# A change to a kernel

A Trainium2 kernel in raw Bass. Each change is traced through the code before it is run; then its result is given, and at the end why.

## The inputs

From the reference program:

~~~python
D_MODEL = 1024
BATCH = 1
SEQ = 256
DEPTH = 1
EPS = 1e-6
CHUNK = 64
GLA_HEADS = 4
GLA_DK = 128
GLA_DV = 256
GLA_QK = GLA_HEADS * GLA_DK
GLA_V = GLA_HEADS * GLA_DV
GLA_GATE_RANK = 16
GLA_GATE_TEMP = 16.0
RET_HEADS = 4
RET_DK = 256
RET_DV = 512
RET_QK = RET_HEADS * RET_DK
RET_V = RET_HEADS * RET_DV
ROPE_BASE = 10000.0
IN_SPLITS = (GLA_QK, GLA_QK, GLA_V, GLA_V, GLA_GATE_RANK, RET_QK, RET_QK, RET_V, RET_V, D_MODEL, D_MODEL)
D_IN = sum(IN_SPLITS)
N_GROUPS = 4
EXPERTS_PER_GROUP = 8
N_EXPERTS = N_GROUPS * EXPERTS_PER_GROUP
TOP_K_IN_GROUP = 2
EXPERT_HIDDEN = 512
EXPERT_BLOCK = 128
DEPTH_2 = 2
N_MIXERS = 2
N_HGRN_LAYERS = (DEPTH_2 + 1) // 2
N_MLA_LAYERS = DEPTH_2 // 2
RMS_EPS = 1e-6
HGRN_EXPAND = 128
HGRN_HEADS = D_MODEL // HGRN_EXPAND
HGRN_VDIM = D_MODEL // HGRN_HEADS
HGRN_CHUNK = 64
MLA_HEADS = D_MODEL // 128
MLA_NOPE = 128
MLA_ROPE = 64
MLA_QK_HEAD = MLA_NOPE + MLA_ROPE
MLA_V_HEAD = 128
MLA_Q_LORA = D_MODEL // 4
ROPE_THETA = 10000.0
def setup_inputs(seed=0):
    out = dict(first_inputs(seed))
    for name, value in second_inputs(seed + 1).items():
        if name != "x":
            out[name + "_2"] = value
    return out
def setup_inputs(seed=0):
    import zlib
    import numpy as np
    out = dict(_drawn_inputs(seed))
    spreads = {}
    factors = {'gla_norm_w': 2.866,
     'router_group_b': 2.753,
     'router_expert_b': 3.168,
     'norm_mix_2': 3.07,
     'norm_ffn_2': 2.961,
     'hgrn_out_norm_2': 4.305,
     'mla_q_a_norm_2': 8.0,
     'mla_kv_a_norm_2': 8.0,
     'mla_q_norm_2': 8.0,
     'mla_k_norm_2': 8.0,
     'ffn_conv_b_2': 5.889}
    for name, (base, spread) in spreads.items():
        noise = np.random.default_rng([zlib.crc32(name.encode()), seed]).standard_normal(out[name].shape)
        drawn = base * np.exp(spread * noise) if base else spread * noise
        out[name] = __import__('jax').numpy.asarray(drawn.astype(out[name].dtype))
    for name, factor in factors.items():
        out[name] = (out[name] * factor).astype(out[name].dtype)
    return out
~~~

## The kernel

This version passes the check below. Parts that the changes do not touch are left out, as marked.

~~~python
from contextlib import ExitStack
import numpy as np
import concourse.bass as bass
from concourse import mybir
F32 = mybir.dt.float32
F32R = mybir.dt.float32r
I32 = mybir.dt.int32
U32 = mybir.dt.uint32
U8 = mybir.dt.uint8
ALU = mybir.AluOpType
ACT = mybir.ActivationFunctionType
AX = mybir.AxisListType
P = 128
T = 256
D = 1024
# ... lines 16 to 22 left out
NE = 32
CAP = 32
# ... lines 25 to 32 left out
NPRM = _at
CCOL = {}
# ... lines 35 to 38 left out
    CCOL[_name], CWIDTH[_name] = _at, _n
    _at += _n
NCST = _at
# ... lines 42 to 45 left out
    def inc(self, *key, by=1):
        self.n += by
        self.value[key] = self.n
        return self.sem, by
    def mark(self, *key):
        self.value[key] = self.n
    def got(self, *key):
        return self.sem, self.value.get(key)
# ... lines 54 to 56 left out
    def wait_ge(self, sem, value):
        if self.passed.get(sem.name, 0) < value:
            self.passed[sem.name] = value
            self.engine.wait_ge(sem, value)
# ... lines 61 to 95 left out
    def wait_ge(self, sem, value):
        pass
    def then_inc(self, sem, value):
        return self
# ... lines 100 to 104 left out
        self.ap, self.taken = ap, []
# ... lines 106 to 109 left out
    for _ in range(n):
        yield
def program(nc, io, out):
    with ExitStack() as ctx:
        signals = []
        def new(name):
            signals.append(Signal(ctx.enter_context(nc.semaphore(name))))
            return signals[-1]
        banks_ps = [ctx.enter_context(nc.psum_tensor(f"bank{i}", [P, 512], F32)) for i in range(8)]
        build = layout(nc, io, out, new, banks_ps)
        quiet = Rehearsal()
        before, fallback, after = build(quiet, quiet, quiet, quiet, quiet)
# ... lines 122 to 127 left out
        before, fallback, after = build(*engines)
# ... lines 129 to 131 left out
        with nc.If(most > CAP):
            fallback()
        nc.end_ifs()
        for e, k in zip(engines, kept):
# ... lines 136 to 142 stand in the diff
        return nc.alloc_sbuf_tensor_at(f"{name}_{made[0]}", list(shape), dt, offset=offset)
    class Room:
        def __init__(self, place, limit):
            self.place, self.limit = place, limit
        def skip(self, nbytes):
            o = self.place
            self.place += (nbytes + 31) // 32 * 32
            assert self.place <= self.limit, (self.place, self.limit)
            return o
        def new(self, shape, dt=F32, name="t"):
            return at(self.skip(int(np.prod(shape[1:])) * (1 if dt is U8 else 4)), shape, dt, name)
    fixed = Room(base, top)
    H = fixed.new([P, 2, D], F32, "H")
    xh_at = fixed.place
# ... lines 157 to 162 left out
    prm, cst = fixed.new([P, NPRM], F32, "prm"), fixed.new([P, NCST], F32, "cst")
# ... lines 164 to 166 left out
    region = fixed.place
# ... lines 168 to 171 left out
    def C(name, p=P):
        return cst[0:p, CCOL[name]:CCOL[name] + CWIDTH[name]]
    def PR(name, i, n=1):
        return prm[:, PCOL[name] + i:PCOL[name] + i + n]
    ident = C("ident")
    tiles, units = [], []
    def cols(K, src, c0, n=256):
# ... lines 179 to 209 left out
    for o, n, cut in ((o_rv, 8, halves_k), (o_rg, 8, halves_c), (o_ma, 4, halves_c), (o_mb, 4, halves_c)):
# ... lines 211 to 219 left out
    N1, TILES1 = len(units), len(tiles)
# ... lines 221 to 243 left out
    for c0, n in ((256, 256), (512, 64), (0, 256)):
# ... lines 245 to 262 left out
    gla_at = m.place
    gq, gk, gv = m.new([P, 4 * T]), m.new([P, 4 * T]), m.new([P, 2, D])
    sig_at = m.place
# ... lines 266 to 275 left out
    RH, RL = at(rv_at, [P, 16, T], F32R, "RH"), at(gla_at, [P, 16, T], F32R, "RL")
# ... lines 277 to 279 left out
    tmp2 = at(m.place, [P, 4, T], F32, "tmp2")
# ... lines 281 to 283 left out
    rows, rows2, vm = m.new([8, T]), m.new([8, T]), m.new([P, 2, 16])
    gup, gd = at(rg_at, [16, 512], F32, "gup"), at(rg_at + 2048, [16, T], F32, "gd")
# ... lines 286 to 315 stand in the diff
    fx = at(us_at + 8 * 8192, [P, 8, T], F32, "fx")
    fh, ft = at(us_at + 9 * 8192, [P, 4, T], F32, "fh"), at(us_at + 9 * 8192 + 4096, [P, T], F32, "ft")
    f_slots = [n for n, o in enumerate(where) if us_at + 16384 <= o < us_at + 10 * 8192]
    w_items = []
    for e in range(NE + 1):
        w_items += [(e, 0, 0), (e, 1, 0), (e, 0, 1), (e, 1, 1)] if e < NE else []
        w_items += [(e - 1, 2, 0), (e - 1, 2, 1)] if e else []
# ... lines 323 to 329 stand in the diff
    slot_end = {s: max(n for n in range(NW) if w_slot[n] == s) for s in range(NS)}
    BRANCH = 13
    N_BRANCH = w_old.index(at_item[BRANCH, 1, 1]) + 1
    again = [max(n for n in range(N_BRANCH) if w_slot[n] == i) for i in f_slots]
    def w_view(n):
        s = wslot[w_slot[n]]
# ... lines 336 to 338 left out
    def w_source(n):
        e, j, half = w_items[n]
        if j < 2:
            return (wg, wu)[j][e, 512 * half:512 * half + 512, :].rearrange("(p four) c -> p (four c)", p=P, four=4)
        return wd[e, 256 * half:256 * half + 256, :].rearrange("(p two) c -> p (two c)", p=P, two=2)
    def w_used(n):
        e, j, half = w_items[n]
        return ("gu", e, half) if j < 2 else ("dn", e, half)
    m = Room(region, end2)
    OH2, OL2 = m.new([P, 8, T], F32R, "OH2"), m.new([P, 8, T], F32R, "OL2")
# ... lines 349 to 355 stand in the diff
    trigs = at(tr_end, [P, 2, 4, 2, 32], F32, "trigs")
    tr_at = tr_end - 2048
    ang2, cos2, sin2, n1 = (at(tr_at + 256 * i, [P, 2, 32], F32, "ang") for i in range(4))
    ni2 = at(tr_at + 1024, [P, 2, 32], I32, "ni")
    posi, posf2 = at(tr_at + 1280, [P, 2], I32, "posi"), at(tr_at + 1312, [P, 2], F32, "posf")
# ... lines 361 to 371 left out
    CH, CL = m.new([P, 4, T], F32R), m.new([P, 4, T], F32R)
# ... lines 373 to 381 left out
    WH, WL, WU = new("w_hi_made"), new("w_lo_made"), new("w_unit_used")
# ... lines 383 to 386 left out
    MIX, GLA, RET, ANG, LB = (Trio(new, n) for n in ("mix", "gla", "ret", "angles", "lower_bound"))
    ROUTE, MOE, FALL = Trio(new, "route"), Trio(new, "experts"), Trio(new, "fallback")
# ... lines 389 to 393 left out
    def build(pe, dve, act, sp, pool):
        bank = [Bank(b) for b in banks_ps]
        b_ = [b.ap for b in bank]
        at_hi, at_lo, at_tile, at_warm = [0], [0], [0], [0]
        def sp_tile():
            j = at_tile[0]
            at_tile[0] += 1
            dst, src, _ = tiles[j]
            if j >= TILES1 + 2 or 2 <= j < TILES1:
                sp.wait_ge(*WH.got(tiles[j - 2][2]))
                sp.wait_ge(*WL.got(tiles[j - 2][2]))
            elif j >= TILES1:
                sp.wait_ge(*MOE.pe.got(*w_used(slot_end[W_RAW[j % 2]])))
            sp.dma_start(dst, src).then_inc(*RAW[j % 2].inc(j, by=16))
        def act_split(upto):
            while at_hi[0] < min(upto, len(units)):
                u = at_hi[0]
                at_hi[0] += 1
                t, v = units[u]
                act.wait_ge(*RAW[t % 2].got(t))
                if u >= N1 + 6 or 4 <= u < N1:
                    act.wait_ge(*WU.got(u - (4 if u < N1 else 6)))
                elif u >= N1 + 4:
                    act.wait_ge(*MOE.pe.got("dn", NE - 1, 1))
                elif u >= N1:
                    act.wait_ge(*MOE.pe.got(*w_used(slot_end[W_HI[(u - N1) // 2]])))
                act.activation(hi_of(u), v, ACT.Copy).then_inc(*WH.inc(u))
# ... lines 421 to 460 left out
        def pe_tile(u, n, b, kt, xh, xl, ready, taken, sides=(), half=False):
# ... lines 462 to 477 left out
        def pe_wide(u, b, kt, n, xh, xl, ready, taken, sides=()):
# ... lines 479 to 496 left out
        def act_warm(func):
            n = at_warm[0]
            at_warm[0] += 1
            act.wait_ge(*EPSV.got("eps"))
            if n:
                act.wait_ge(*WARM.got(n - 1))
            act.activation(warmed[:, 0:1], epst[:, 0:1], func).then_inc(*WARM.inc(n))
        def act_norm(i, xs, wname, w0, after, between=None):
# ... lines 505 to 514 left out
        def act_norm_out(i, xs, src, wname, w0, between=None):
            S = NORM
            for c in range(4):
                act.activation(xs[:, 1, 256 * c:256 * c + 256], src[:, 1, 256 * c:256 * c + 256], ACT.Copy,
                               scale=st[:, 1:2]).then_inc(*S.act.inc(i, "x", c))
# ... lines 520 to 522 left out
            for kk in range(0, 8, 2):
                act.wait_ge(*S.pe.got(i, "t", kk))
                for j in range(2):
                    act.activation(XH[:, kk + j, :], b_[kk // 2][:, j * T:(j + 1) * T], ACT.Copy,
                                   scale=PR(wname, w0 + kk + j)).then_inc(*S.act.inc(i, "h", kk + j))
        def dve_norm(i, xs, wname, w0, after, between=None):
# ... lines 529 to 588 left out
        def pe_scores(X, nh, lv, kl, ql, of_level):
            for h0 in range(0, nh, 2):
# ... lines 591 to 593 left out
                for g in range(4):
                    c0 = (2 * h0 + g) * P
# ... lines 596 to 724 left out
        def act_rstd(X, n, src, sq, width, row, b, after, hold=()):
# ... lines 726 to 973 left out
        def sp_before():
            sp.dma_start(H[:, :, :], io["x"].rearrange("b (t p) d -> p (b t) d", p=P)).then_inc(*LD["x"].inc(by=16))
            sp.dma_start(cst[:, :], io["cst"]).then_inc(*LD["cst"].inc(by=16))
            sp_tile()
            sp.dma_start(prm[:, :], io["prm"]).then_inc(*LD["prm"].inc(by=16))
            sp.dma_start(gup[:, :], io["gla_gk_up"].rearrange("l r c -> (l r) c")).then_inc(*LD["gup"].inc(by=16))
            sp.dma_start(pos[:, :], io["positions"].to_broadcast([P, T])).then_inc(*LD["pos"].inc(by=16))
            sp_tile()
# ... lines 982 to 1016 stand in the diff
                sp.wait_ge(*MOE.pe.got(*w_used(w_old[n])))
            sp.dma_start(w_place(n), w_source(n)).then_inc(*WS[w_slot[n]].inc(n, by=16))
# ... lines 1019 to 1078 left out
        def act_mixer():
# ... lines 1080 to 1085 left out
            def keep(t, dst, func, name, i, scale=1.0):
                act.wait_ge(*WU.got(2 * t))
                act.activation(dst[:, 2 * i:2 * i + 2, :], b_[t % 4][:, :].rearrange("p (j n) -> p j n", j=2), func,
                               scale=scale).then_inc(*MIX.act.inc(name, i))
# ... lines 1090 to 1107 left out
            for i in range(8):
                act_wide(2 * t - 1, 2, sides)
                act.wait_ge(*WU.got(2 * t))
                for t_ in range(2):
                    act.activation(rv[:, t_, 256 * i:256 * i + 256], b_[t % 4][:, t_ * 256:t_ * 256 + 256], ACT.Copy,
                                   accum_out=vm[:, t_, i:i + 1]).then_inc(*MIX.act.inc("rv", i, t_))
# ... lines 1114 to 1121 left out
                    act.wait_ge(*GLA.dve.got("OL", 3))
                    keep(t, dst, ACT.Sigmoid, name, i)
                    t += 1
# ... lines 1125 to 1147 stand in the diff
            dve.memset(epst[:, :], EPS).then_inc(*EPSV.inc("eps"))
            dve_norm(0, xs1, "norm_mix_w", 0, [(LD["x"], ())], lambda: dve_split(1))
            dve_tile(0, 1, 2)
            sides = [dve_gla(), dve_angles()]
            def rotary(t, dst, name, h):
                x1, x2 = b_[t % 4][:, 0:T], b_[t % 4][:, T:2 * T]
                dve.wait_ge(*WU.got(2 * t))
# ... lines 1155 to 1193 left out
            for i in range(8):
                dve_split(re_unit(t, i) + 3)
                dve.wait_ge(*WU.got(re_unit(t, i)))
# ... lines 1197 to 1205 left out
            dve.wait_ge(*RET.act.got("RH", 3))
            dve.wait_ge(*RET.dve.got("RL", 3))
            dve.tensor_tensor(rw[:, :, :], rwv, gain, ALU.mult).then_inc(*ROUTE.dve.inc("rw"))
            dve.memset(g8[:, :, :], -3e38).then_inc(*ROUTE.dve.inc("g8"))
            for i in range(4):
                dve_split(min(2 * t - 1 + 4, N1))
                dve.wait_ge(*WU.got(2 * t))
                n, new_h = (256, b_[t % 4].rearrange("p (t n) -> p t n", t=2)) if i < 3 else (128, b_[t % 4].rearrange("p (t n) -> p t n", t=2))
                for c in range(256 // n):
                    hs = H[:, :, 256 * i + n * c:256 * i + n * c + n]
# ... lines 1216 to 1225 stand in the diff
            for s, key in b.taken:
                pe.wait_ge(*s.got(*key))
            pe.wait_ge(*LD["cst"].got())
            for j in range(2):
                k = 2 * i + j
                pe.wait_ge(*MIX.dve.got("half" if (i, j) == (3, 0) else "H", i))
                for t in range(2):
                    done = pe.transpose(b.ap[:, j * T + t * P:j * T + t * P + P], H[:, t, k * P:(k + 1) * P], ident)
            done.then_inc(*ROUTE.pe.inc("turned", i))
            b.taken = [(ROUTE.act, ("XT", i))]
        def pe_logits(i):
# ... lines 1237 to 1240 left out
            pe.wait_ge(*ROUTE.dve.got("rw"))
            pe.wait_ge(*ROUTE.act.got("XT", i))
# ... lines 1243 to 1245 left out
            if i == 3:
                done.then_inc(*ROUTE.pe.inc("logits"))
                bank[6].taken = bank[7].taken = [(ROUTE.dve, ("lg", 1))]
        def pe_route():
# ... lines 1250 to 1255 left out
            pe.wait_ge(*ROUTE.act.got("tri"))
            pe.wait_ge(*ROUTE.dve.got("chosen"))
            ltri, ones = tri[:, 0:P], tri[:, P:2 * P]
            pe.matmul(b.ap[:, 0:NE], ltri, chosen[:, 0, :], start=True, stop=True)
            pe.matmul(b.ap[:, NE:2 * NE], ones, chosen[:, 0, :], start=True, stop=False)
            pe.matmul(b.ap[:, NE:2 * NE], ltri, chosen[:, 1, :], start=False, stop=True).then_inc(*ROUTE.pe.inc("ranks"))
# ... lines 1262 to 1265 left out
            pe.matmul(b.ap[:, 0:NE], ones, chosen[:, 0, :], start=True, stop=False)
            pe.matmul(b.ap[:, 0:NE], ones, chosen[:, 1, :], start=False, stop=True).then_inc(*ROUTE.pe.inc("counts"))
            b.taken = [(ROUTE.dve, ("most",))]
# ... lines 1269 to 1275 stand in the diff
            act.activation(XT[:, 2 * i:2 * i + 2, :], b_[4 + i % 2].rearrange("p (j n) -> p j n", j=2), ACT.Copy).then_inc(*ROUTE.act.inc("XT", i))
        def act_route():
            R = ROUTE.act
            act_squares(3, [0])
            act_turned(3)
            act.wait_ge(*ROUTE.dve.got("sum"))
            act.wait_ge(*EPSV.got("eps"))
            act.activation(st[:, 32:34], st[:, 48:50], ACT.Sqrt, bias=epst[:, 0:1], scale=1.0 / D).then_inc(*R.inc("root"))
            act.wait_ge(*ROUTE.dve.got("rstd"))
            act.wait_ge(*WU.got(N1 - 1))
            for q in range(2):
                for t in range(2):
                    part = slice(512 * q, 512 * q + 512)
                    act.activation(uP[:, t, part].rearrange("t (four p) -> t four p", four=4),
                                   H[:, t, part].rearrange("t (p four) -> t four p", four=4), ACT.Copy,
                                   scale=st[:, t:t + 1]).then_inc(*R.inc("uP", q, t))
            act_warm(ACT.Exp)
            act.wait_ge(*ROUTE.dve.got("-max"))
            for i in range(2):
# ... lines 1295 to 1313 stand in the diff
            dve.tensor_reduce(st[:, 48:50], st[:, 40:48].rearrange("p (t i) -> p t i", t=2), AX.X, ALU.add).then_inc(*R.inc("sum"))
            dve.wait_ge(*ROUTE.act.got("root"))
            dve.reciprocal(st[:, 0:2], st[:, 32:34]).then_inc(*R.inc("rstd"))
            dve.wait_ge(*R.got("rstd"))
            dve.wait_ge(*ROUTE.pe.got("logits"))
# ... lines 1319 to 1349 left out
            iota = C("iota")[:, 0:NE].rearrange("p (a n) -> p a n", a=1).to_broadcast([P, 2, NE])
# ... lines 1351 to 1353 left out
            dve.tensor_tensor(chosen[:, :, :], mt[:, :, :], oh[:, :, :], ALU.add).then_inc(*R.inc("chosen"))
            dve.tensor_tensor(wk[:, :, 2:3], e8[:, :, 1:2], e8[:, :, 0:1], ALU.subtract).then_inc(*R.inc("second-first"))
            dve.wait_ge(*R.got("chosen"))
            dve.wait_ge(*ROUTE.pe.got("ranks"))
            rk3 = b_[2][:, 0:2 * NE].rearrange("p (a n) -> p a n", a=2)
            dve.scalar_tensor_tensor(rk_[:, :, :], rk3, 1.0, chosen[:, :, :], ALU.add, ALU.mult).then_inc(*R.inc("rank"))
            one_hot(0)
            one_hot(1)
            dve.wait_ge(*ROUTE.pe.got("counts"))
# ... lines 1363 to 1365 left out
            dve.wait_ge(*ROUTE.act.got("ratio"))
            dve.tensor_scalar(wk[:, :, 4:5], wk[:, :, 3:4], 1.0, None, ALU.add).then_inc(*R.inc("w1"))
            dve.wait_ge(*R.got("w1"))
            dve.tensor_tensor(wk[:, :, 4:5], wk[:, :, 4:5], wk[:, :, 1:2], ALU.mult).then_inc(*R.inc("w2"))
            dve.wait_ge(*R.got("w2"))
            dve.reciprocal(wk[:, :, 5:6], wk[:, :, 4:5]).then_inc(*R.inc("w3"))
            dve.wait_ge(*R.got("w3"))
            dve.tensor_tensor(wk[:, :, 6:7], wk[:, :, 5:6], wk[:, :, 3:4], ALU.mult).then_inc(*R.inc("w4"))
            dve.tensor_tensor(wt[:, :, :], oh[:, :, :], wk[:, :, 5:6].to_broadcast([P, 2, NE]), ALU.mult).then_inc(*R.inc("wt1"))
            dve.wait_ge(*R.got("wt1"))
            dve.tensor_tensor(em[:, :, :], mt[:, :, :], wk[:, :, 6:7].to_broadcast([P, 2, NE]), ALU.mult).then_inc(*R.inc("wt2"))
            dve.wait_ge(*R.got("wt2"))
# ... lines 1378 to 1421 stand in the diff
                    if k == 3:
                        mid()
                b.taken = [(M.dve, ("hid", e))]
            def weights_of(p_):
# ... lines 1426 to 1432 stand in the diff
                b.taken = [(M.act, ("sw", p_))]
            def turn_hid(e):
                b = bank[2]
                for s, key in b.taken:
                    pe.wait_ge(*s.got(*key))
                pe.wait_ge(*M.dve.got("hid", e))
# ... lines 1439 to 1443 left out
            def down(e):
# ... lines 1445 to 1447 left out
                pe.wait_ge(*M.dve.got("hidT", e))
                for c in range(4):
                    n = at_item[e, 2, c // 2]
                    pe.wait_ge(*WS[w_slot[n]].got(n))
                    for j in range(4):
                        done = pe.matmul(b.ap[32 * j:32 * j + 32, 0:256], hidT[e % 2][:, c % 2, c // 2, :],
                                         w_view(n)[:, c % 2, 256 * j:256 * j + 256], start=(c == 0), stop=(c == 3))
                    if c % 2:
# ... lines 1456 to 1462 stand in the diff
                for t_ in range(2):
                    for j in range(2):
# ... lines 1465 to 1487 stand in the diff
                if e >= 1:
                    down(e - 1)
            turn_hid(NE - 1)
            down(NE - 1)
            combine(NE // 4 - 1)
            yield
# ... lines 1494 to 1520 stand in the diff
                act.wait_ge(*M.pe.got("gu", e, 1))
                act.activation(sg[64:128, :], b_[e % 2][0:64, 0:256], ACT.Silu).then_inc(*M.act.inc("sg", e))
                if e == BRANCH:
                    yield
                if e == NE - 1:
                    act_warm(ACT.Sqrt)
                if e >= 1:
                    down(e - 1)
            down(NE - 1)
# ... lines 1530 to 1544 stand in the diff
                dve.wait_ge(*M.pe.got("turned", e))
# ... lines 1546 to 1557 stand in the diff
                        n = 2 * t_ + j
                        hs = H[:, t_, 512 * j:512 * j + 512]
                        if p_:
                            dve.wait_ge(*M.dve.got("H", p_ - 1, n))
                        dve.wait_ge(*M.pe.got("sum", p_, n))
                        dve.tensor_tensor(hs, hs, b_[c_bank(p_, n)][:, :], ALU.add).then_inc(*M.dve.inc("H", p_, n))
                        if last:
                            dve.wait_ge(*LD["wrow"].got())
                            dve.wait_ge(*M.dve.got("H", p_, n))
                            dve.tensor_tensor(gained[:, t_, 512 * j:512 * j + 512], hs, wrow[:, 512 * j:512 * j + 512],
                                              ALU.mult).then_inc(*last.dve.inc("G", t_, j))
            dve.wait_ge(*ROUTE.act.got("uP", 1, 1))
# ... lines 1570 to 1579 stand in the diff
                dve.tensor_tensor(hid[e % 2][:, :], sg[64:128, :], b_[e % 2][64:128, 0:256], ALU.mult).then_inc(*M.dve.inc("hid", e))
                if e == BRANCH:
# ... lines 1582 to 1590 left out
        def sp_fallback():
            F = FALL
            sp.wait_ge(*MOE.dve.got("hid", BRANCH))
            for n in again:
                sp.wait_ge(*WS[w_slot[n]].got(n))
            for e in range(NE):
                for j, (w, kk) in enumerate(((wg, 8), (wu, 8), (wd, 4))):
                    if e:
                        sp.wait_ge(*(F.pe.got("gu", e - 1, 3) if j < 2 else F.pe.got("dn", e - 1, 3)))
# ... lines 1600 to 1700 left out
            dve.tensor_tensor(st[:, 30:32], st[:, 8:12:2], st[:, 9:12:2], ALU.add).then_inc(*S.dve.inc("sum"))
# ... lines 1702 to 1705 left out
        def act_first_out():
# ... lines 1707 to 1711 left out
            for t in range(2):
                act.wait_ge(*NORM.dve.got(3, "x", 3))
                act.activation(H[:, t, :], gained[:, t, :], ACT.Copy, scale=st[:, 4 + t:5 + t]).then_inc(*S.act.inc("H", t))
# ... lines 1715 to 1730 left out
            pool.memset(QE_[:, :], 0.0).then_inc(*CLEAR.inc("Q"))
            pool.memset(KE_[:, :], 0.0).then_inc(*CLEAR.inc("K"))
# ... lines 1733 to 1739 stand in the diff
            sp.wait_ge(*HG.dve.got("H", 3))
            sp.dma_start(posi[:, :], io["pos2"]).then_inc(*LD["pos2"].inc(by=16))
            while at_tile[0] < len(tiles):
                sp_tile()
# ... lines 1744 to 1882 left out
                dve.tensor_tensor(hs, hs, b_[i].rearrange("p (t n) -> p t n", t=2), ALU.add).then_inc(*HG.dve.inc("H", i))
# ... lines 1884 to 2006 left out
                    dve.tensor_tensor(hs, hs, b_[4 + 2 * t + c][:, :], ALU.add).then_inc(*F.dve.inc("H", t, c))
# ... lines 2008 to 2127 left out
        def act_mla(after):
# ... lines 2129 to 2135 left out
            def latent_norm(j):
                act.wait_ge(*X.dve.got("sq", sq_latent(j, 1)))
                act.activation(cs2[:, 8 + 2 * j:10 + 2 * j], cs2[:, 2 * j:2 * j + 2], ACT.Sqrt, bias=epst[:, 0:1],
                               scale=1.0 / 256).then_inc(*X.act.inc("croot", j))
                act.wait_ge(*X.dve.got("crstd", j))
                act.activation(cn[:, 1, 256 * j:256 * j + 256], cc[:, 1, 256 * j:256 * j + 256], ACT.Copy,
                               scale=cs2[:, 13 + 2 * j:14 + 2 * j]).then_inc(*X.act.inc("cn", j))
            def turn_latent(j):
                act.wait_ge(*X.pe.got("cT", j))
                for k in range(2):
                    act.activation(CH[:, 2 * j + k, :], b_[T_BANK[j]][:, k * T:(k + 1) * T], ACT.Copy,
                                   scale=PR(("q_a", "kv_a")[j], k)).then_inc(*X.act.inc("CH", j, k))
# ... lines 2148 to 2162 left out
            def k_scale(i):
                act.wait_ge(*X.dve.got("ksum", i))
                act.activation(rr[:, 1, :, 4 * i:4 * i + 4], ss[:, 1, :, 4 * i:4 * i + 4], ACT.Sqrt, bias=epst[:, 0:1],
                               scale=1.0 / 192).then_inc(*X.act.inc("kroot", i))
# ... lines 2167 to 2174 left out
            def q_scale(i):
                act.wait_ge(*X.dve.got("sq", sq_heads("q", i, 1, 1) + 1))
                act.activation(rr[:, 0, :, 4 * i:4 * i + 4], ss[:, 0, :, 4 * i:4 * i + 4], ACT.Sqrt, bias=epst[:, 0:1],
                               scale=1.0 / 192).then_inc(*X.act.inc("qroot", i))
# ... lines 2179 to 2231 left out
        def dve_mla(after):
# ... lines 2233 to 2308 left out
            def score(h):
                s, m, mx, parts = ps[h % 3], C("maskb"), 4 * h, ((0, P), (P, 384))
# ... lines 2311 to 2357 left out
                dve.tensor_tensor(hs, hs, b_[i].rearrange("p (t n) -> p t n", t=2), ALU.add).then_inc(*X.dve.inc("H", i))
# ... lines 2359 to 2402 left out
def constants():
# ... lines 2404 to 2417 left out
    cst = np.concatenate([np.asarray(c[n], np.float32) for n in CCOL], 1)
# ... lines 2419 to 2434 left out
def kernel(**inputs):
# ... lines 2436 to 2442 left out
    parts = {"norm_mix_w": columns(g["norm_mix_w"]), "norm_ffn_w": columns(g["norm_ffn_w"]),
# ... lines 2444 to 2450 left out
    arrays = {n: np.ascontiguousarray(g[n]) for n in INS}
    arrays["prm"] = np.ascontiguousarray(np.concatenate([parts[n] for n in PCOL], 1))
# ... lines 2453 to 2459 stand in the diff
        io[n] = nc.dram_tensor(f"in_{n}_dram", a.shape, mybir.dt.from_np(a.dtype), kind="ExternalInput").ap()
    out = nc.dram_tensor("out_0_dram", (1, T, D), F32, kind="ExternalOutput").ap()
# ... lines 2462 to 2464 left out
~~~

## The check

Each version is built for the chip and then run in the instruction-level simulator with its race detector on. The run must end, and the outputs must be finite and agree with the reference within bounds. A version can fail by a data race, a semaphore race, a deadlock, NaN or inf, wrong values, a read of memory that it has not written, or a refusal by the build. The simulator fills memory that was never written with NaN and refuses most reads of bytes that still belong to an earlier tile.

## Change 1, to the kernel above

~~~diff
--- before.py
+++ after.py
@@ -136,7 +136,7 @@
             e.passed = k
         after()
 def layout(nc, io, out, new, banks_ps):
-    base, top = 16512, nc.sbuf_usable_end
+    low, base, top = 1152, 16512, nc.sbuf_usable_end
     made = [0]
     def at(offset, shape, dt=F32, name="t"):
         made[0] += 1
@@ -286,30 +286,29 @@
     xs1 = at(rv_at, [P, 2, D], F32, "xs")
     pos, posf = at(rv_at + 12288, [P, T], I32, "pos"), at(rv_at + 13312, [P, T], F32, "posf")
     wide = at(region, [P, len(LEVELS), P], F32, "wide")
-    m = Room(region, sig_at)
-    uP = m.new([P, 2, D], F32, "uP")
-    xg_at = m.place
-    xg = [m.new([P, 8, 4 * CAP], F32, "xg") for _ in range(2)]
-    wrow = at(xg_at, [P, D], F32, "wrow")
-    squared = at(m.place, [P, 2, 4, 256], F32, "squared")
-    outp = [m.new([P, D], F32, "outp") for _ in range(2)]
-    hq = [m.new([P, 2, 4, CAP], F32, "hq") for _ in range(2)]
-    sw = [m.new([P, T], F32, "sw") for _ in range(2)]
+    m = Room(region, gla_at)
+    uP, outp = m.new([P, 2, D], F32, "uP"), m.new([P, D], F32, "outp")
+    xg = [m.new([P, 8, 2 * CAP], F32, "xg") for _ in range(2)]
+    wrow = at(region, [P, D], F32, "wrow")
+    m = Room(low + 8192, base)
+    squared = at(m.place, [P, 7, 256], F32, "squared")
+    hq, sw = [m.new([P, 2, 2, CAP], F32, "hq") for _ in range(2)], m.new([P, T], F32, "sw")
     gw = [m.new([P, 2, 4, CAP], F32, "gw") for _ in range(2)]
-    hid = [m.new([2 * CAP, 256], F32, "hid") for _ in range(2)]
+    sg, hid = m.new([P, 256], F32, "sg"), [m.new([2 * CAP, 256], F32, "hid") for _ in range(2)]
     m = Room(sig_at + 11 * 8192, top)
-    sg, hidT = m.new([P, 256], F32, "sg"), [m.new([P, 2, 2, CAP], F32, "hidT") for _ in range(2)]
+    hidT = [m.new([P, 2, 2, CAP], F32, "hidT") for _ in range(2)]
     rw, tri = m.new([P, 8, 36], F32, "rw"), m.new([P, 2 * P], F32R, "tri")
-    chosen = m.new([P, 2, NE], F32R, "chosen")
+    chosen, squared7 = m.new([P, 2, NE], F32R, "chosen"), m.new([P, 256], F32, "squared")
     lg, em, wt, mt, rk_, rest = (m.new([P, 2, n]) for n in (36, NE, NE, NE, NE, NE))
     g8, gi, e8, ei, eif, oh, p4, wk = (m.new([P, 2, 8], F32), m.new([P, 2, 8], U32), m.new([P, 2, 8]),
                                        m.new([P, 2, 8], U32), m.new([P, 2, 8]), m.new([P, 2, NE]), m.new([P, 2, 8]),
                                        m.new([P, 2, 16]))
     XT = at(xh_at, [P, 8, T], F32, "XT")
     us_at = sig_at
-    where = [us_at + 8192 * i for i in (2, 3, 4, 8, 9, 10)] + [xh_at + 8192] + [us_at + 8192 * i for i in (5, 6, 7, 0, 1)]
+    where = [low] + [us_at + 8192 * i for i in (2, 3, 4, 8, 9, 10)] + [xh_at + 8192]
+    where += [us_at + 8192 * i for i in (5, 6, 7)] + [gla_at, gla_at + 8192] + [us_at + 8192 * i for i in (0, 1)]
     where += [raw_at + 8192, raw_at] + [split_at + 8192 * i for i in (1, 3, 0, 2)] + [xh_at]
-    W_RAW, W_HI, W_LO = (13, 12), (16, 14), (17, 15)
+    W_RAW, W_HI, W_LO = (16, 15), (19, 17), (20, 18)
     wslot = [at(o, [P, 2048], F32, "wu") for o in where]
     wg, wu, wd = (io[n].rearrange("l e k c -> (l e) k c") for n in ("expert_w_gate", "expert_w_up", "expert_w_down"))
     wbuf = [at(us_at + 16384 + 16384 * i, [P, 4096], F32, "wf") for i in range(3)]
@@ -323,7 +322,7 @@
     NW, NS = len(w_items), len(wslot)
     w_slot, w_old = list(range(NS)), [None] * NS
     for n in range(NW):
-        if len(w_slot) < NW and not (NW - len(w_slot) <= 13 and 12 <= w_slot[n] < 18):
+        if len(w_slot) < NW and not (NW - len(w_slot) <= 13 and 15 <= w_slot[n] < 21):
             w_slot.append(w_slot[n])
             w_old.append(n)
     at_item = {item: n for n, item in enumerate(w_items)}
@@ -349,7 +348,7 @@
     q_, k_, c_ = m.new([P, 8, T]), m.new([P, 8, T]), m.new([P, 8 * T])
     E_, QE_, KE_ = m.new([P, 8 * T]), m.new([P, 8 * T]), m.new([P, 8 * T])
     xs3 = at(m.place, [P, 2, D], F32, "xs3")
-    gained = at(region, [P, 2, D], F32, "gained")
+    gained = at(gla_at, [P, 2, D], F32, "gained")
     v_, g_, S_, o_ = m.new([P, 2, D]), m.new([P, 8, T]), m.new([P, 8, 3, P]), m.new([P, 8, T])
     tmps, rowss = [m.new([P, 4, T]) for _ in range(2)], [m.new([8, T]) for _ in range(2)]
     tr_end = end2 - 2048
@@ -982,35 +981,39 @@
             sp.dma_start(wide[:, :, :], io["msk"].rearrange("p (l i) -> p l i", i=P)).then_inc(*LD["msk"].inc(by=16))
             sp.dma_start(Sr[:, :, :, :], io["dec"].rearrange("p (h a i) -> p h a i", h=4, a=3)).then_inc(*LD["dec"].inc(by=16))
             while at_tile[0] < 49:
+                if at_tile[0] == 40:
+                    sp_weights(0)
                 sp_tile()
             sp.wait_ge(*GLA.act.got("OH", 3))
             sp.wait_ge(*GLA.dve.got("OL", 3))
             sp.wait_ge(*RET.act.got("RH", 3))
             sp.wait_ge(*RET.dve.got("RL", 3))
-            for n in range(7):
-                if n == 6:
+            for n in range(1, 8):
+                if n == 7:
                     sp.wait_ge(*WU.got(2 * 44))
                 sp_weights(n)
                 sp_tile()
             while at_tile[0] < TILES1 - 1:
                 sp_tile()
             sp.wait_ge(*WU.got(2 * 56))
-            for n in range(7, 10):
+            sp_weights(8)
+            sp_weights(9)
+            sp_tile()
+            for n in range(10, 13):
                 sp_weights(n)
-            sp_tile()
             sp.wait_ge(*MIX.act.got("OH", 7))
             sp.wait_ge(*MIX.dve.got("OL", 7))
-            sp_weights(10)
-            sp_weights(11)
-            for n in (12, 13):
-                sp.wait_ge(*WH.got(tiles[TILES1 - 14 + n][2]))
-                sp.wait_ge(*WL.got(tiles[TILES1 - 14 + n][2]))
+            sp_weights(13)
+            sp_weights(14)
+            for n in (15, 16):
+                sp.wait_ge(*WH.got(tiles[TILES1 - 17 + n][2]))
+                sp.wait_ge(*WL.got(tiles[TILES1 - 17 + n][2]))
                 sp_weights(n)
-            for n in range(14, 18):
-                sp.wait_ge(*WU.got(N1 - (2 if n < 16 else 1)))
+            for n in range(17, 21):
+                sp.wait_ge(*WU.got(N1 - (2 if n < 19 else 1)))
                 sp_weights(n)
             sp.wait_ge(*ROUTE.pe.got("logits"))
-            for n in range(18, N_BRANCH):
+            for n in range(21, N_BRANCH):
                 sp_weights(n)
         def sp_weights(n):
             if w_old[n] is not None:
@@ -1125,23 +1128,22 @@
             for i in range(4):
                 act_tile(2 * t - 1, 2, 2, sides)
                 t += 1
+            act.wait_ge(*RET.act.got("RH", 3))
+            act.wait_ge(*RET.dve.got("RL", 3))
+            act.activation(tri[:, :], cst[:, CCOL["ltri"]:CCOL["ltri"] + 2 * P], ACT.Copy).then_inc(*ROUTE.act.inc("tri"))
+            act_warm(ACT.Sqrt)
             for i in range(8):
                 act_split(re_unit(t, i) + 3)
                 act.wait_ge(*MIX.dve.got("merged", i))
                 act.wait_ge(*WU.got(96))
                 act.activation(OH[:, i, :], sig_a[:, i, :], ACT.Copy).then_inc(*MIX.act.inc("OH", i))
                 t += 1
-            act_split(2 * t + 1)
-            act.wait_ge(*RET.act.got("RH", 3))
-            act.wait_ge(*RET.dve.got("RL", 3))
-            act.activation(tri[:, :], cst[:, CCOL["ltri"]:CCOL["ltri"] + 2 * P], ACT.Copy).then_inc(*ROUTE.act.inc("tri"))
-            act_warm(ACT.Sqrt)
             for i in range(4):
                 act_split(min(2 * t - 1 + 4, N1))
+                if i >= 2:
+                    act_turned(i - 2)
                 if i >= 1:
                     act_squares(i - 1, range(2))
-                if i >= 2:
-                    act_turned(i - 2)
                 t += 1
             act_turned(2)
         def dve_mixer():
@@ -1216,10 +1218,10 @@
                     done = dve.tensor_tensor(hs, hs, new_h[:, :, n * c:n * c + n], ALU.add)
                     done.then_inc(*MIX.dve.inc("half" if n * c + n < 256 else "H", i))
                 t += 1
-        X_ORDER = [(0, 0), (0, 1), (0, 2), (0, 3)] + [(e // 4 + 1, e % 4) for e in range(NE - 4)]
+        X_ORDER = [(0, 0), (0, 1)] + [(e // 2 + 1, e % 2) for e in range(NE - 2)]
         x_bank = {key: 6 + n % 2 for n, key in enumerate(X_ORDER)}
         def c_bank(p_, j=None):
-            n = (5 * p_ - 4 if p_ else 0) if j is None else 5 * p_ + 2 + j
+            n = 5 * p_ if j is None else 5 * p_ + 1 + j
             return 4 + n % 2
         def pe_turn(i):
             b = bank[4 + i % 2]
@@ -1269,7 +1271,7 @@
         def act_squares(i, blocks):
             act.wait_ge(*MIX.dve.got("H", i))
             for t in blocks:
-                act.activation(squared[:, t, i, :], H[:, t, 256 * i:256 * i + 256], ACT.Square,
+                act.activation(squared[:, 2 * i + t, :], H[:, t, 256 * i:256 * i + 256], ACT.Square,
                                accum_out=st[:, 40 + 4 * t + i:41 + 4 * t + i]).then_inc(*ROUTE.act.inc("sq", i, t))
         def act_turned(i):
             act.wait_ge(*ROUTE.pe.got("turned", i))
@@ -1295,19 +1297,19 @@
                 act.activation(p4[:, i, 0:4], g8[:, i, 0:4], ACT.Exp, bias=wk[:, i, 0:1], accum_out=wk[:, i, 1:2]).then_inc(*R.inc("sum", i))
             act.wait_ge(*ROUTE.dve.got("second-first"))
             act.activation(wk[:, :, 3:4], wk[:, :, 2:3], ACT.Exp).then_inc(*R.inc("ratio"))
-        def one_hot(p_):
-            if p_ >= 2:
-                dve.wait_ge(*MOE.pe.got("x", p_ - 2, 3))
-                dve.wait_ge(*MOE.dve.got("gw", p_ - 2))
-            io_ = C("iota")[:, 1:CAP + 1].rearrange("p (o a n) -> p o a n", a=1, o=1).to_broadcast([P, 2, 4, CAP])
-            of = rk_[:, :, 4 * p_:4 * p_ + 4].rearrange("p t (n a) -> p t n a", a=1).to_broadcast([P, 2, 4, CAP])
+        def one_hot(r):
+            if r >= 2:
+                dve.wait_ge(*MOE.pe.got("x", r - 2, 1))
+                dve.wait_ge(*MOE.dve.got("gw", r - 2))
+            io_ = C("iota")[:, 1:CAP + 1].rearrange("p (o a n) -> p o a n", a=1, o=1).to_broadcast([P, 2, 2, CAP])
+            of = rk_[:, :, 2 * r:2 * r + 2].rearrange("p t (n a) -> p t n a", a=1).to_broadcast([P, 2, 2, CAP])
             dve.wait_ge(*ROUTE.dve.got("rank"))
-            dve.tensor_tensor(hq[p_ % 2][:, :, :, :], io_, of, ALU.is_equal).then_inc(*MOE.dve.inc("hq", p_))
+            dve.tensor_tensor(hq[r % 2][:, :, :, :], io_, of, ALU.is_equal).then_inc(*MOE.dve.inc("hq", r))
         def dve_route():
             R = ROUTE.dve
             dve.wait_ge(*R.got("g8"))
             dve.wait_ge(*MIX.dve.got("H", 3))
-            dve.scalar_tensor_tensor(squared[:, 1, 3, :], H[:, 1, 768:1024], 1.0, H[:, 1, 768:1024], ALU.mult, ALU.mult,
+            dve.scalar_tensor_tensor(squared7[:, :], H[:, 1, 768:1024], 1.0, H[:, 1, 768:1024], ALU.mult, ALU.mult,
                                      accum_out=st[:, 47:48]).then_inc(*R.inc("sq"))
             dve.wait_ge(*R.got("sq"))
             dve.wait_ge(*ROUTE.act.got("sq", 3, 0))
@@ -1378,44 +1380,42 @@
             dve.tensor_tensor(wt[:, :, :], wt[:, :, :], em[:, :, :], ALU.add).then_inc(*R.inc("wt"))
             dve.wait_ge(*R.got("wt"))
             dve.scalar_tensor_tensor(rest[:, :, :], rk_[:, :, :], float(CAP + 1), wt[:, :, :], ALU.is_ge, ALU.mult).then_inc(*R.inc("rest"))
-        def pe_gather(q, parts):
-            for d2 in parts:
-                b = bank[x_bank[q, d2]]
-                for s, key in b.taken:
-                    pe.wait_ge(*s.got(*key))
-                pe.wait_ge(*MOE.dve.got("hq", q))
+        def pe_gather(r, half):
+            b = bank[x_bank[r, half]]
+            for s, key in b.taken:
+                pe.wait_ge(*s.got(*key))
+            pe.wait_ge(*MOE.dve.got("hq", r))
+            for i in range(2):
+                pe.wait_ge(*ROUTE.act.got("uP", half, i))
+            for j in range(4):
+                d = 4 * half + j
                 for i in range(2):
-                    pe.wait_ge(*ROUTE.act.got("uP", d2 // 2, i))
-                for j in range(2):
-                    d = 2 * d2 + j
-                    for i in range(2):
-                        done = pe.matmul(b.ap[:, j * P:(j + 1) * P], uP[:, i, d * P:(d + 1) * P],
-                                         hq[q % 2][:, i, :, :].rearrange("p n c -> p (n c)"), start=(i == 0), stop=(i == 1))
-                done.then_inc(*MOE.pe.inc("x", q, d2))
-                b.taken = [(MOE.act, ("x", q, 2 * d2 + 1))]
-        def act_gather(q, parts):
-            for d2 in parts:
-                if q >= 2:
-                    act.wait_ge(*MOE.pe.got("gu", 4 * q - 5, 1))
-                act.wait_ge(*MOE.pe.got("x", q, d2))
-                for j in range(2):
-                    d = 2 * d2 + j
-                    act.activation(xg[q % 2][:, d, :], b_[x_bank[q, d2]][:, j * P:(j + 1) * P], ACT.Copy,
-                                   scale=PR("norm_ffn_x", d)).then_inc(*MOE.act.inc("x", q, d))
+                    done = pe.matmul(b.ap[:, 64 * j:64 * j + 64], uP[:, i, d * P:(d + 1) * P],
+                                     hq[r % 2][:, i, :, :].rearrange("p n c -> p (n c)"), start=(i == 0), stop=(i == 1))
+            done.then_inc(*MOE.pe.inc("x", r, half))
+            b.taken = [(MOE.act, ("x", r, 4 * half + 3))]
+        def act_gather(r, half):
+            if r >= 2:
+                act.wait_ge(*MOE.pe.got("gu", 2 * r - 3, 1))
+            act.wait_ge(*MOE.pe.got("x", r, half))
+            for j in range(4):
+                d = 4 * half + j
+                act.activation(xg[r % 2][:, d, :], b_[x_bank[r, half]][:, 64 * j:64 * j + 64], ACT.Copy,
+                               scale=PR("norm_ffn_x", d)).then_inc(*MOE.act.inc("x", r, d))
         def pe_experts():
             M = MOE
             def gate_up(e, mid):
-                q, c0 = e // 4, (e % 4) * CAP
+                r, c0 = e // 2, (e % 2) * CAP
                 b = bank[e % 2]
                 for s, key in b.taken:
                     pe.wait_ge(*s.got(*key))
                 for k in range(8):
                     half = k // 4
-                    pe.wait_ge(*M.act.got("x", q, k))
+                    pe.wait_ge(*M.act.got("x", r, k))
                     for j in range(4):
                         n = at_item[e, j // 2, half]
                         pe.wait_ge(*WS[w_slot[n]].got(n))
-                        done = pe.matmul(b.ap[32 * j:32 * j + 32, 0:256], xg[q % 2][:, k, c0:c0 + CAP],
+                        done = pe.matmul(b.ap[32 * j:32 * j + 32, 0:256], xg[r % 2][:, k, c0:c0 + CAP],
                                          w_view(n)[:, k % 4, 256 * (j % 2):256 * (j % 2) + 256], start=(k == 0), stop=(k == 7))
                     if k % 4 == 3:
                         done.then_inc(*M.pe.inc("gu", e, half))
@@ -1426,7 +1426,7 @@
                 i, b = p_ % 2, bank[c_bank(p_)]
                 for s, key in b.taken:
                     pe.wait_ge(*s.got(*key))
-                pe.wait_ge(*M.dve.got("gw", p_))
+                pe.wait_ge(*M.dve.got("gw", 2 * p_ + 1))
                 for t in range(2):
                     done = pe.transpose(b.ap[:, t * P:(t + 1) * P], gw[i][:, t, :, :].rearrange("p n c -> p (n c)"), ident)
                 done.then_inc(*M.pe.inc("gw", p_))
@@ -1456,7 +1456,6 @@
                         done.then_inc(*M.pe.inc("dn", e, c // 2))
                 b.taken = [(M.act, ("out", e, 1)), (M.dve, ("out", e, 3))]
             def combine(p_):
-                i = p_ % 2
                 pe.wait_ge(*M.act.got("sw", p_))
                 pe.wait_ge(*M.act.got("out", 4 * p_ + 3, 1))
                 pe.wait_ge(*M.dve.got("out", 4 * p_ + 3, 3))
@@ -1465,23 +1464,23 @@
                         b = bank[c_bank(p_, 2 * t_ + j)]
                         for s, key in b.taken:
                             pe.wait_ge(*s.got(*key))
-                        pe.matmul(b.ap[:, :], sw[i][:, t_ * P:t_ * P + P], outp[i][:, 512 * j:512 * j + 512], start=True,
+                        pe.matmul(b.ap[:, :], sw[:, t_ * P:t_ * P + P], outp[:, 512 * j:512 * j + 512], start=True,
                                   stop=True).then_inc(*M.pe.inc("sum", p_, 2 * t_ + j))
                         b.taken = [(M.dve, ("H", p_, 2 * t_ + j))]
-            pe_gather(0, range(2))
+            pe_gather(0, 0)
             for e in range(NE):
-                if 0 < e < NE - 4:
-                    pe_gather(e // 4 + 1, [e % 4])
+                if 0 < e < NE - 2:
+                    pe_gather(e // 2 + 1, e % 2)
                 def mid():
                     if e == 0:
-                        pe_gather(0, (2, 3))
-                        pe_gather(1, [0])
+                        pe_gather(0, 1)
+                        pe_gather(1, 0)
                     if e >= 1:
                         turn_hid(e - 1)
-                    if e % 4 == 2:
+                    if e % 4 == 3:
                         weights_of(e // 4)
-                        if e >= 6:
-                            combine(e // 4 - 1)
+                    if e % 4 == 1 and e >= 5:
+                        combine(e // 4 - 1)
                 gate_up(e, mid)
                 if e == BRANCH:
                     yield
@@ -1494,27 +1493,26 @@
         def act_experts():
             M = MOE
             def weights_of(p_):
-                if p_ >= 2:
-                    act.wait_ge(*M.pe.got("sum", p_ - 2, 3))
+                if p_:
+                    act.wait_ge(*M.pe.got("sum", p_ - 1, 3))
                 act.wait_ge(*M.pe.got("gw", p_))
-                act.activation(sw[p_ % 2][:, :], b_[c_bank(p_)][:, 0:T], ACT.Copy).then_inc(*M.act.inc("sw", p_))
+                act.activation(sw[:, :], b_[c_bank(p_)][:, 0:T], ACT.Copy).then_inc(*M.act.inc("sw", p_))
             def down(e):
                 i, p_ = e % 4, e // 4
-                o = outp[p_ % 2]
-                if p_ >= 2:
-                    act.wait_ge(*M.pe.got("sum", p_ - 2, 3))
+                if p_:
+                    act.wait_ge(*M.pe.got("sum", p_ - 1, 3))
                 act.wait_ge(*M.pe.got("dn", e, 1))
                 for j in range(2):
-                    act.activation(o[32 * i:32 * i + 32, 256 * j:256 * j + 256], b_[3][32 * j:32 * j + 32, 0:256],
+                    act.activation(outp[32 * i:32 * i + 32, 256 * j:256 * j + 256], b_[3][32 * j:32 * j + 32, 0:256],
                                    ACT.Copy).then_inc(*M.act.inc("out", e, j))
-            act_gather(0, range(2))
+            act_gather(0, 0)
             for e in range(NE):
-                if 0 < e < NE - 4:
-                    act_gather(e // 4 + 1, [e % 4])
+                if 0 < e < NE - 2:
+                    act_gather(e // 2 + 1, e % 2)
                 if e == 0:
-                    act_gather(0, (2, 3))
-                    act_gather(1, [0])
-                if e % 4 == 2:
+                    act_gather(0, 1)
+                    act_gather(1, 0)
+                if e % 4 == 3:
                     weights_of(e // 4)
                 if e >= 1:
                     act.wait_ge(*M.dve.got("hid", e - 1))
@@ -1530,15 +1528,17 @@
             yield
         def dve_experts():
             M = MOE
-            def weights_of(p_):
-                w4 = wt[:, :, 4 * p_:4 * p_ + 4].rearrange("p a (n o) -> p a n o", o=1).to_broadcast([P, 2, 4, CAP])
+            def weights_of(r):
+                p_ = r // 2
+                w2 = wt[:, :, 2 * r:2 * r + 2].rearrange("p a (n o) -> p a n o", o=1).to_broadcast([P, 2, 2, CAP])
                 dve.wait_ge(*ROUTE.dve.got("wt"))
-                dve.wait_ge(*MOE.dve.got("hq", p_))
+                dve.wait_ge(*MOE.dve.got("hq", r))
                 if p_ >= 2:
                     dve.wait_ge(*M.pe.got("gw", p_ - 2))
-                dve.tensor_tensor(gw[p_ % 2][:, :, :, :], hq[p_ % 2][:, :, :, :], w4, ALU.mult).then_inc(*M.dve.inc("gw", p_))
-                if p_ + 2 < NE // 4:
-                    one_hot(p_ + 2)
+                dve.tensor_tensor(gw[p_ % 2][:, :, 2 * (r % 2):2 * (r % 2) + 2, :], hq[r % 2][:, :, :, :], w2,
+                                  ALU.mult).then_inc(*M.dve.inc("gw", r))
+                if r + 2 < NE // 2:
+                    one_hot(r + 2)
             def turn_hid(e):
                 if e >= 2:
                     dve.wait_ge(*M.pe.got("dn", e - 2, 1))
@@ -1546,12 +1546,11 @@
                 dve.tensor_copy(hidT[e % 2][:, :, :, :], b_[2][:, 0:4 * CAP].rearrange("p (c h n) -> p c h n", c=2, h=2)).then_inc(*M.dve.inc("hidT", e))
             def down(e):
                 i, p_ = e % 4, e // 4
-                o = outp[p_ % 2]
-                if p_ >= 2:
-                    dve.wait_ge(*M.pe.got("sum", p_ - 2, 3))
+                if p_:
+                    dve.wait_ge(*M.pe.got("sum", p_ - 1, 3))
                 dve.wait_ge(*M.pe.got("dn", e, 1))
                 for j in (2, 3):
-                    dve.tensor_copy(o[32 * i:32 * i + 32, 256 * j:256 * j + 256], b_[3][32 * j:32 * j + 32, 0:256]).then_inc(*M.dve.inc("out", e, j))
+                    dve.tensor_copy(outp[32 * i:32 * i + 32, 256 * j:256 * j + 256], b_[3][32 * j:32 * j + 32, 0:256]).then_inc(*M.dve.inc("out", e, j))
             def combine(p_, last=None):
                 for t_ in range(2):
                     for j in range(2):
@@ -1570,10 +1569,10 @@
             for e in range(NE):
                 if e >= 1:
                     turn_hid(e - 1)
-                if e % 4 == 2:
-                    weights_of(e // 4)
-                    if e >= 6:
-                        combine(e // 4 - 1)
+                if e % 2 == 1:
+                    weights_of(e // 2)
+                if e % 4 == 1 and e >= 5:
+                    combine(e // 4 - 1)
                 if e >= 2:
                     dve.wait_ge(*M.pe.got("turned", e - 2))
                 dve.wait_ge(*M.act.got("sg", e))
@@ -1733,7 +1732,7 @@
         def sp_after():
             for n in range(N_BRANCH, NW):
                 sp_weights(n)
-            sp.wait_ge(*MOE.pe.got("gu", 27, 1))
+            sp.wait_ge(*MOE.pe.got("x", NE // 2 - 1, 1))
             sp.dma_start(wrow[:, :], io["prm2"]).then_inc(*LD["wrow"].inc(by=16))
             while at_tile[0] < TILES1 + 24:
                 sp_tile()
@@ -2453,7 +2452,7 @@
     arrays["prm2"] = np.ascontiguousarray(row(g["norm_final_w"]))
     arrays["pos2"] = np.ascontiguousarray(g["positions_2"].reshape(2, P).T)
     arrays["cst"], arrays["msk"], arrays["dec"] = constants()
-    nc = bacc.Bacc("TRN2", target_bir_lowering=False, num_devices=1)
+    nc = bacc.Bacc("TRN2", target_bir_lowering=False, num_devices=1, dynamic_dma_scratch_size=1024)
     io, launch = {}, {}
     for n, a in arrays.items():
         launch[f"in_{n}_dram"] = a
~~~

### Trace

1. Hunks in order.
- `layout`: adds `low` = 1152; the build call gets `dynamic_dma_scratch_size=1024`.
- Expert buffers: `uP`, one `outp` and half-width `xg` at `region`; `squared`, `hq`, one `sw`, `gw`, `sg`, `hid` below `base`; `squared7` new in the top room. `where` gains `low`, `gla_at`, `gla_at + 8192`; W_RAW/W_HI/W_LO renumbered.
- The reuse loop excludes slots 15 to 20. `gained` moves to `gla_at`, `wrow` to `region`.
- `sp_before`: weight 0 issued at tile 40, the rest renumbered.
- `act_mixer`: `tri` and the warm-up moved earlier, one split removed, `act_turned` before `act_squares`.
- `X_ORDER`, gather, one-hot and DVE's weighting go from groups of four experts to pairs `r`; `c_bank` is renumbered but stays per four; combine stays per four but moves to e%4==1.
- `sp_after`: the `wrow` wait changes.

2. Does the low room hold? `Room(low + 8192, base)` runs from 9344 to 16512, so 7168 bytes. `hq` 2×512, `sw` 1024, `gw` 2×1024, `sg` 1024, `hid` 2×1024 sum to 7168, exactly full. `squared` [P,7,256] is also 7168. Slot 0 covers 1152 to 9344. The old base 16512 is 16384+128; the new low 1152 is 1024+128, so the reserve shrinks with the scratch. The Trainium skill names that carveout as the SWDGE descriptor ring; every printed DMA is issued by `sp`, and `pool` shows only memsets.

3. Region room: 8192+4096+2×2048 = 16384 up to `gla_at`. The old room filled uP 8192, xg 8192, outp 8192, hq 2048, sw 2048, gw 2048, hid 2048 = 32768 below `sig_at`. `gq`, `gk`, `gv` take 4096+4096+8192 = 16384 of that, so `gla_at - region` is at least 16384. It fits. In the top room `squared7` (1024) replaces `sg` (1024), so the sum is unchanged.

4. `squared` overlays `hq`, `sw`, `gw`, `sg`, `hid`. Indices: `2 * i + t` gives 0..5 for i<3, and i=3, t=0 gives 6; the seventh block ends at the limit. Can `one_hot(0)` overwrite a square still being written? `dve_route` waits `ROUTE.act.got("sq", 3, 0)`, the last ACT square, before anything leading to "rank". `hid` and `gw` come later on the same queue. `sw` and `sg` are ACT's own later writes, behind waits on PE results that depend on that DVE work. Ordered.

5. Slots. Order: 0 low; 1-6 us 2,3,4,8,9,10; 7 xh+8192; 8-10 us 5,6,7; 11,12 gla; 13,14 us 0,1; 15 raw+8192; 16 raw; 17-20 split 1,3,0,2; 21 xh. W_RAW (16,15) is raw 0, raw 1; W_HI (19,17) is split 0, 1; W_LO (20,18) is split 2, 3. All match the old meaning. The wait index `TILES1 - 17 + n` gives TILES1-2 for n=15 and TILES1-1 for 16, as the old -14 gave for 12 and 13. Slots 17,18 wait N1-2 and 19,20 wait N1-1, the old pairing. Weight 21 follows "logits". `f_slots` is found by address, so it follows.

6. Weights 11 and 12 go to `gla_at`, where `RL` ([P,16,T], 16384 bytes) lives. Is RL dead? They stand after `sp.wait_ge(*WU.got(2 * 56))`. With a one-unit tile 0 and two units per later tile, counting the splits gives 45 tiles to the end of the mb tiles (last 44, the other SP wait), 49 after the GLA output (WU 96, the ACT wait before rewriting `OH`), and 57 after the retention output: tile 56 is its last. The tile list is partly left out, but old weights 7-9 relied on this same count. After it PE has read RL.

7. Weight 0 at tile 40: its bytes have no earlier writer in the printed code, and `w_old[0]` is None. One tile is still issued per weight for n=1..7; moving the last tile between 9 and 10 keeps the tile count.

8. `tri` earlier: ACT waits RH 3 and RL 3 before splitting the retention-output units, the first two excepted. Can that cycle? Those units read RH and RL, so RL cannot depend on them, and the 8-trip loop passes no `sides`, so the retention work is emitted before it. The removed `act_split(2 * t + 1)` is covered by the next `act_split(min(2 * t - 1 + 4, N1))`, which asks for 2t+3. What else lies under `tri`'s bytes in that loop is left out.

9. Gather. Banks: (0,0) 6, (0,1) 7, (1,0) 6, (1,1) 7. PE issues (0,0); mid of e=0 issues (0,1),(1,0); e=1 issues (1,1); e=2 issues (2,0); e=29 issues (15,1). ACT has the same order. Four 64-column groups fill 256 columns, each closed before the next starts, so clearing has_written bits across the bank loses no sum. `xg[r % 2]` for r=2 waits gu(1,1), the last expert of r=0; r=15 waits gu(27,1), the last of r=13.

10. One-hot. DVE at e=1 runs `weights_of(0)` then `one_hot(2)`, which waits x(0,1) (PE, e=0) and gw 0. PE needs hq 2 at e=2. At e=3, `one_hot(3)` waits x(1,1) from e=1; PE needs it at e=4. No cycle. `gw[0]` halves are filled at r=0 and r=1; PE `weights_of(0)` at e=3 waits gw 1, issued by DVE at e=3 after `turn_hid(2)`, whose transpose PE issues earlier in the same `mid`. r=4 refills `gw[0]` behind `M.pe.got("gw", 0)`.

11. Single `outp` and `sw`. PE e=5 `mid`: `combine(0)` needs sw 0 (ACT e=3) and out(3,·) (ACT and DVE end of e=4). Banks: weights 0 in 4, sums 5,4,5,4; weights 1 in 5, sums 4,5,4,5, alternating. The third sum waits H(0,0), from DVE `combine(0)` at e=5; ahead of that stands `one_hot(4)`, waiting x(2,1) from PE e=3. ACT and DVE `down(4)` wait sum(0,3), issued before PE's own `down(4)`. At e=7 ACT `weights_of(1)` waits sum(0,3), already done. Last: combine(6) at e=29 precedes down(28); `weights_of(7)` at e=31; combine(7) after down(31). No deadlock.

12. At BRANCH=13 PE has issued `combine(2)` before its yield, and DVE drains it before hid 13; SP's fallback waits that hid. Most fallback lines are left out.

13. `wrow` overwrites the first half of `uP`; `MOE.pe.got("x", NE // 2 - 1, 1)` is the last gather, so all reads are over.

14. `gained` at `gla_at` shares slot 11. DVE writes it after sum(7,·), which PE issues after every down. Then `q_` begins at `region + 16384`, possibly these bytes. Could `q_` be written while `act_first_out` still copies `gained` into H? Writing `q_` needs PE tiles over XH, which ACT makes from the normalised `gained`. Whether the H copies precede the XH copies, and which engine writes `q_`, is left out. No printed line shows a violation.

15. Nothing printed fails. The riskiest new accesses are the gla slots over RL, closed by `sp.wait_ge(*WU.got(2 * 56))`, and `gained` over `q_`, only partly visible. The small scratch is a lesser risk. The forecast is a pass, with a race on `gained` as the likeliest alternative.

Verdict before the run: it passes the check (chance of passing: 78 in 100).

### Result

The version passed the check. It also gave the right result on a Trainium2 chip.

## Why change 1 passed

A near version deadlocked:

~~~text
DeadlockException: Deadlock detected!
simulate(): machine quiescent with 24 timeline(s) still parked — deadlock:
  core 0 I-10748: parked on SemWait { wait: SyncWait { sync_type: semaphore, id: 141, ant_name: Some("norm_dve"), wait_mode: sem_ge_imm, wait_value: Some(26), wait_reg: None }, receive_overhead_ns: 35 }
  core 0 I-486: parked on SemWait { wait: SyncWait { sync_type: semaphore, id: 161, ant_name: Some("experts_pe"), wait_mode: sem_ge_imm, wait_value: Some(16), wait_reg: None }, receive_overhead_ns: 0 }
[cut]
~~~

From that version to this one:

~~~diff
--- before.py
+++ after.py
@@ -1222,5 +1222,5 @@
         x_bank = {key: 6 + n % 2 for n, key in enumerate(X_ORDER)}
         def c_bank(p_, j=None):
-            n = (5 * p_ - 4 if p_ else 0) if j is None else 5 * p_ + 2 + j
+            n = 5 * p_ if j is None else 5 * p_ + 1 + j
             return 4 + n % 2
         def pe_turn(i):
@@ -1478,5 +1478,5 @@
                     if e >= 1:
                         turn_hid(e - 1)
-                    if e % 4 == 2:
+                    if e % 4 == 3:
                         weights_of(e // 4)
                     if e % 4 == 1 and e >= 5:
@@ -1513,5 +1513,5 @@
                     act_gather(0, 1)
                     act_gather(1, 0)
-                if e % 4 == 2:
+                if e % 4 == 3:
                     weights_of(e // 4)
                 if e >= 1:
~~~

The riskiest point is the hand-over of `gw`. Each `gw` tile is now filled by two DVE calls, `if e % 2 == 1: weights_of(e // 2)`, while PE transposes the whole tile after `pe.wait_ge(*M.dve.got("gw", 2 * p_ + 1))`. The second half for `p_` = 0 comes from DVE's trip e = 3, behind `turn_hid(2)`.

With `if e % 4 == 3`, PE issues the transpose of hid 2 before `weights_of(0)` in the same `mid`, so DVE can pass. ACT's `weights_of(0)` stands ahead of its sg 3, which gw 1 does not need.

The near version had `if e % 4 == 2` on both engines. PE at e = 2 then waits for gw 1. DVE at e = 2 waits for sg 2, which ACT issues only after gw 0 from PE and after gu(2, 1), the second half of PE's stopped `gate_up`. That is a cycle.

The message fits. Taking one increment per hidden transpose (that line is left out), PE's increments number gu(2, 0) 13, turned 1 14, gw 0 15 and gu(2, 1) 16; I-486 is parked on `experts_pe` 16. It is likely SP refilling a slot; the `norm_dve` wait is likely downstream. The deciding rule is from the code: a wait must not precede, on its own queue, work its producer needs. Moving only one engine was not run.

The trace in hindsight. Step 10 decided it: gw 1 is "issued by DVE at e=3 after `turn_hid(2)`, whose transpose PE issues earlier in the same `mid`". The near version breaks that order. Recounted: 7168 bytes in the low room, 16384 in the region room, the slot map, `x_bank`, and sums in banks 5,4,5,4 then 4,5,4,5. Step 1 is loose on the reuse loop: `NW - len(w_slot) <= 13` leaves out slots 15 to 20 only once 13 or fewer weights remain to be placed. Step 6 rested on a tile list partly left out; step 8 on unseen contents of the top room; step 12 on fallback lines; step 14 on unseen order around `q_`. In the simulator the pass shows no race there on the path that ran; whether the fallback was taken is not shown. The chip result was also right, which does not by itself prove the absence of a race.

To carry over. When a buffer that one engine filled in one call is filled in several later calls, recompute the loop trip of the last fill and check that each consumer's wait stands after everything that fill depends on in the consumer's own queue.
